# A change to a kernel

A Trainium2 kernel in raw Bass. Each change is traced through the code before it is run; then its result is given, and at the end why.

## The inputs

From the reference program:

~~~python
D_MODEL = 1024
BATCH = 1
SEQ = 128
DEPTH = 2
DEC_BATCH = 1
DEC_SEQ = 2048
PAST_LEN = 256
GRID_W = 64
N_MIXERS = 2
N_ATTN_LAYERS = (DEPTH + 1) // 2
N_MLSTM_LAYERS = DEPTH // 2
HEAD_DIM = 64
N_HEADS = D_MODEL // HEAD_DIM
N_KV_HEADS = N_HEADS // 4
GROUP = N_HEADS // N_KV_HEADS
WINDOW = 128
QBLK = 128
KWIN = QBLK + 2 * WINDOW
ROPE_BASE = 10000.0
ATTN_Q_DIM = N_HEADS * HEAD_DIM
ATTN_KV_DIM = N_KV_HEADS * HEAD_DIM
ATTN_IN_DIM = 2 * ATTN_Q_DIM + 2 * ATTN_KV_DIM
M_HEADS = 8
M_HD = D_MODEL // M_HEADS
M_DIM = M_HEADS * M_HD
M_CHUNK = 64
M_IN_DIM = 5 * M_DIM + 4 * M_HEADS
EPS = 1e-6
kernel_name = 'hybrid_dit_swa_mlstm_step'
_drawn_inputs = setup_inputs
def setup_inputs(seed: int = 0) -> dict:
    key = jax.random.key(seed)
    ks = jax.random.split(key, 24)
    def nrm(k, shape, s):
        return s * jax.random.normal(k, shape, dtype=jnp.float32)
    D = D_MODEL
    i_bias = nrm(ks[19], (N_MLSTM_LAYERS, 2, M_HEADS), 0.1)
    f_bias = 3.0 + nrm(ks[20], (N_MLSTM_LAYERS, 2, M_HEADS), 0.5)
    b_gates = jnp.stack([i_bias[:, 0], f_bias[:, 0], i_bias[:, 1], f_bias[:, 1]], axis=1).reshape(N_MLSTM_LAYERS, 4 * M_HEADS)
    return {
        'x_prompt': nrm(ks[0], (BATCH, SEQ, D), 1.0),
        'x_sample': nrm(ks[1], (DEC_BATCH, DEC_SEQ, D), 1.0),
        'cache_k': nrm(ks[2], (DEC_BATCH, N_ATTN_LAYERS, PAST_LEN, N_KV_HEADS, HEAD_DIM), 1.0),
        'cache_v': nrm(ks[3], (DEC_BATCH, N_ATTN_LAYERS, PAST_LEN, N_KV_HEADS, HEAD_DIM), 1.0),
        'state_C': nrm(ks[4], (DEC_BATCH, N_MLSTM_LAYERS, 2, M_HEADS, M_HD, M_HD), 0.5),
        'state_n': nrm(ks[5], (DEC_BATCH, N_MLSTM_LAYERS, 2, M_HEADS, M_HD), 0.5),
        'state_m': nrm(ks[6], (DEC_BATCH, N_MLSTM_LAYERS, 2, M_HEADS), 0.5),
        'c': nrm(ks[7], (DEC_BATCH, D), 1.0),
        'c_ctx': nrm(ks[8], (D,), 1.0),
        'attn_norm_w': 1.0 + nrm(ks[9], (N_ATTN_LAYERS, D), 0.02),
        'attn_ada_w': nrm(ks[10], (N_ATTN_LAYERS, D, 3 * D), 0.5 * D ** -0.5),
        'attn_ada_b': nrm(ks[11], (N_ATTN_LAYERS, 3 * D), 0.02),
        'attn_w_in': nrm(ks[12], (N_ATTN_LAYERS, D, ATTN_IN_DIM), D ** -0.5),
        'attn_sink': nrm(ks[13], (N_ATTN_LAYERS, N_HEADS), 0.5),
        'attn_w_out': nrm(ks[14], (N_ATTN_LAYERS, ATTN_Q_DIM, D), ATTN_Q_DIM ** -0.5),
        'mlstm_norm_w': 1.0 + nrm(ks[15], (N_MLSTM_LAYERS, D), 0.02),
        'mlstm_ada_w': nrm(ks[16], (N_MLSTM_LAYERS, D, 3 * D), 0.5 * D ** -0.5),
        'mlstm_ada_b': nrm(ks[17], (N_MLSTM_LAYERS, 3 * D), 0.02),
        'mlstm_w_in': nrm(ks[18], (N_MLSTM_LAYERS, D, M_IN_DIM), D ** -0.5),
        'mlstm_b_gates': b_gates,
        'mlstm_w_out': nrm(ks[21], (N_MLSTM_LAYERS, M_DIM, D), M_DIM ** -0.5),
        'final_norm_w': 1.0 + nrm(ks[22], (D,), 0.02),
    }
def setup_inputs(seed=0):
    import zlib
    import numpy as np
    out = dict(_drawn_inputs(seed))
    spreads = {}
    factors = {'state_m': 11.548,
     'attn_norm_w': 2.898,
     'attn_sink': 64.0,
     'final_norm_w': 21.443,
     'cache_k': 8.0,
     'cache_v': 8.0,
     'state_C': 3.294,
     'state_n': 3.922}
    for name, (base, spread) in spreads.items():
        noise = np.random.default_rng([zlib.crc32(name.encode()), seed]).standard_normal(out[name].shape)
        drawn = base * np.exp(spread * noise) if base else spread * noise
        out[name] = __import__('jax').numpy.asarray(drawn.astype(out[name].dtype))
    for name, factor in factors.items():
        out[name] = (out[name] * factor).astype(out[name].dtype)
    return out
~~~

## The kernel

This version passes the check below. Parts that the changes do not touch are left out, as marked.

~~~python
from contextlib import ExitStack
import concourse.bass as bass
from concourse import mybir
F32 = mybir.dt.float32
F32R = mybir.dt.float32r
BF16 = mybir.dt.bfloat16
ALU = mybir.AluOpType
ACT = mybir.ActivationFunctionType
AX = mybir.AxisListType
ds = bass.ds
P = 128
D = 1024
KT = D // P
SAMPLE = 2048
NS = SAMPLE // P
CTX = NS
NT = NS + 1
T = NT * P
PAST = 256
HD = 64
# ... lines 21 to 27 left out
NG = len(GROUPS)
KPAD = PAST
KLAT = KPAD + P
KREQ = KLAT + SAMPLE + P
KCOLS = KREQ + P
VT_LAT = KLAT // P
VT_REQ = KREQ // P
VTILES = KCOLS // P
# ... lines 36 to 51 left out
def at(n):
    return n + 1
def settle(E, eng):
    eng.sem_inc(E.s_tick, 1)
class NormTranspose:
    def __init__(self, E, ctx, layer, src, src_ready):
        nc = E.nc
        self.E, self.layer, self.src, self.src_ready = E, layer, src, src_ready
        sb = lambda n, s, d=F32: ctx.enter_context(nc.sbuf_tensor(f"{n}{layer}", s, d))
        sem = lambda n: E.semaphore(f"{n}{layer}")
# ... lines 62 to 75 left out
        self.bank = [E.bank[4:6], E.bank[6:8]]
# ... lines 77 to 82 left out
    def act_stats(self, eng, n, j):
        self.src_ready(eng, n, j)
        eng.wait_ge(self.s_tp, free(n))
        eng.activation(self.xn[j][:, :], self.src[j][:, :], ACT.Square,
                       accum_out=self.ss[:, j:j + 1]).then_inc(self.s_sq, 1)
        eng.wait_ge(self.s_sq, over(n))
        eng.wait_ge(self.s_rs, free(n))
        eng.activation(self.std[:, j:j + 1], self.ss[:, j:j + 1], ACT.Sqrt,
                       bias=self.E.eps[:, 0:1], scale=1.0 / D).then_inc(self.s_std, 1)
# ... lines 92 to 100 left out
    def pe_transpose(self, eng, n, j):
# ... lines 102 to 104 left out
        for k in range(KT):
            out = self.bank[j][k // 4][:, (k % 4) * P:(k % 4 + 1) * P]
            last = eng.transpose(out, self.xn[j][:, k * P:(k + 1) * P], self.E.ident[:, :])
        last.then_inc(self.s_tp, 1)
    def act_modulate(self, eng, n, j, cond):
        E, l = self.E, self.layer
        eng.wait_ge(self.s_tp, over(n))
        eng.wait_ge(self.s_lo, free(n))
        for k in range(4):
            last = eng.activation(self.htmp[j][:, k, :], self.bank[j][0][:, k * P:(k + 1) * P],
                                  ACT.Identity, bias=E.hshift[:, l, cond, k:k + 1],
                                  scale=E.hscale[:, l, cond, k:k + 1])
        last.then_inc(self.s_ha, 1)
    def dve_modulate(self, eng, n, j, cond):
        E, l = self.E, self.layer
        eng.wait_ge(self.s_tp, over(n))
        for k in range(4, KT):
            last = eng.tensor_scalar(self.htmp[j][:, k, :], self.bank[j][1][:, (k - 4) * P:(k - 3) * P],
# ... lines 123 to 134 left out
def phase_pre(E):
    nc = E.nc
    with ExitStack() as ctx:
        sb = lambda n, s, d=F32: ctx.enter_context(nc.sbuf_tensor(n, s, d))
        sem = lambda n: E.semaphore(n)
# ... lines 140 to 166 left out
        with nc.Block() as block:
# ... lines 168 to 305 left out
            def _(pe):
                pe.sem_inc(N.s_tp, 2)
                pe.wait_ge(s_const, 96)
                pe.transpose(vecps[:, 0:48], vecrows[:, :], E.ident[0:48, 0:48]).then_inc(s_vec, 1)
                pe.wait_ge(s_ck, 64)
                for t in range(2):
                    for h in range(NKV):
                        ins = pe.transpose(E.bank[4 + t][:, h * P:(h + 1) * P],
                                           ckr[:, t, h, :, :].rearrange("p r d -> p (r d)"), E.ident[:, :])
                    ins.then_inc(s_ckt, 1)
                pe.wait_ge(s_silu, 7)
                def turn(n):
                    layer, c = n // 6, n % 6
                    pe.wait_ge(s_row, n + 1)
                    if layer == 1:
                        pe.wait_ge(s_mod, 1)
                    for b in range(4):
                        at0 = ((c % 2) * 4 + b) * 33
                        ins = pe.transpose(modps[c // 2][:, at0:at0 + 33], mod_rows[c % 2][:, b * P:(b + 1) * P],
                                           E.ident[0:33, 0:33])
                    ins.then_inc(s_turned, 1)
                for n in range(12):
# ... lines 328 to 335 left out
                    if 1 <= c <= 4:
                        turn(n - 1)
                pe.wait_ge(s_ckc, 1)
                pair_loop(pe, lambda n, j, i, last: N.pe_transpose(pe, n, j))
class Projection:
    def __init__(self, E, ctx, tag, blocks_per_iter):
        nc = E.nc
        self.E, self.B = E, blocks_per_iter
        sb = lambda n, s, d=F32: ctx.enter_context(nc.sbuf_tensor(f"{tag}_{n}", s, d))
        sem = lambda n: E.semaphore(f"{tag}_{n}")
# ... lines 346 to 353 left out
    def sp_load(self, sp, n, pieces):
        sp.wait_ge(self.s_lo, at(n * 2))
        settle(self.E, sp)
        for c0, src in pieces:
            w = src.shape[-1]
            sp.dma_start(self.raw[:, :, c0:c0 + w], src).then_inc(self.s_raw, 16)
    def pool_hi(self, pool, n, loads):
        pool.wait_ge(self.s_raw, at(loads * 16))
        for half in range(2):
# ... lines 363 to 366 left out
            settle(self.E, pool)
            k = slice(4 * half, 4 * half + 4)
            pool.tensor_copy(self.hi[:, k, :], self.raw[:, k, :]).then_inc(self.s_hi, 1)
    def act_hi(self, act, n, loads):
        act.wait_ge(self.s_raw, at(loads * 16))
        for half in range(2):
# ... lines 373 to 376 left out
            k = slice(4 * half, 4 * half + 4)
            act.copy(self.hi[:, k, :], self.raw[:, k, :]).then_inc(self.s_hi, 1)
    def dve_lo(self, dve, n):
        for half in range(2):
            dve.wait_ge(self.s_hi, at(n * 2 + half + 1))
            k = slice(4 * half, 4 * half + 4)
            dve.tensor_tensor(self.lo[:, k, :], self.raw[:, k, :], self.hi[:, k, :],
                              ALU.subtract).then_inc(self.s_lo, 1)
    def pe_unit(self, pe, n, g, bank):
        E = self.E
        t0, t1 = GROUPS[g]
        tok = slice(t0 * P, t1 * P)
# ... lines 389 to 398 left out
def phase_attn(E):
    nc = E.nc
    SWAP = [(p + 16) % 32 for p in range(32)]
    with ExitStack() as ctx:
# ... lines 403 to 416 stand in the diff
        negm = sb("negm", [P, 2, 2])
        rsum = sb("rsum", [P, 2, 2])
# ... lines 419 to 425 stand in the diff
        (s_shuf, s_cos, s_rope, s_gth, s_release, s_kdup, s_vT, s_vS, s_kvo, s_kvst, s_ckl, s_cvl,
         s_const, s_pad, s_sin) = (sem(x) for x in (
# ... lines 428 to 438 stand in the diff
        ROPES = 3 * NG
        def kv_columns(kv):
            return [(0, w_in[:, :, ds(kv * HD + 2 * D, HD)]), (HD, w_in[:, :, ds(kv * HD + (2 * D + NKV * HD), HD)])]
# ... lines 442 to 447 stand in the diff
            return t0 * P, lat * P, (t1 - t0) * P - lat * P
        E.start_at_one()
        with nc.Block() as block:
            @block.sync
            def _(sp):
                sp.dma_start(sink[:, :], E.a["attn_sink"].partition_broadcast(P)).then_inc(s_const, 16)
                J.sp_load(sp, 0, kv_columns(0))
                def head(kv, last):
                    rope = 0
                    def load_weights(m):
                        col = (0 if kinds[m] == "q" else D) + (m - 1) // 2 * P
                        J.sp_load(sp, kv * 5 + m, [(0, w_in[:, :, ds(kv * (2 * P) + col, P)])])
                    for m, kind in enumerate(kinds):
                        if m < 4:
                            load_weights(m + 1)
                        if kind == "kv":
                            sp.wait_ge(s_S, at(kv * (2 * NU)))
                            settle(E, sp)
                            with nc.allow_non_contiguous_dma(reason="rows of one head"):
# ... lines 467 to 474 stand in the diff
                                b = rope % 2
                                if rope >= 2:
                                    sp.wait_ge(s_rope, at(kv * ROPES + rope - 1))
                                else:
# ... lines 479 to 481 left out
                        if kind == "kv":
                            sp.wait_ge(s_kvo, at(kv * 2 + 2))
                            settle(E, sp)
                            with nc.allow_non_contiguous_dma(reason="rows of one head"):
                                sp.dma_start(E.new_k[:, ds(kv * HD, HD)], kvout[:, 0, :]).then_inc(s_kvst, 16)
                                sp.dma_start(E.new_v[:, ds(kv * HD, HD)], kvout[:, 1, :]).then_inc(s_kvst, 16)
                        if kind == "g":
                            sub = m // 2 - 1
                            if sub == 1 and not last:
                                J.sp_load(sp, kv * 5 + 5, kv_columns(kv + 1))
                            sp.wait_ge(s_og, at(kv * (2 * NT) + (sub + 1) * NT))
                            sp.dma_start(E.ogT_dram[ds(kv * 2 + sub, 1), :, :].rearrange("a p t -> (a p) t"), gT[:, :]).then_inc(s_ogst, 16)
                all_heads(sp, NKV, head)
                sp.wait_ge(s_ogst, at(16 * 2 * NKV))
                sp.wait_ge(s_kvst, at(32 * NKV))
            @block.gpsimd
# ... lines 498 to 505 stand in the diff
                    for m, kind in enumerate(kinds):
# ... lines 507 to 520 stand in the diff
                        rows, dst, off = (HD, kT, KLAT) if kind == "kv" else (P, qT, 0)
                        for g in range(NG):
                            t0, wl, wc = lat_ctx(g)
                            b = rope % 2
                            if g == NG - 1:
# ... lines 526 to 528 left out
                            prod = pool.tensor_tensor(shuf[b][0:rows, 0:wl], shuf[b][0:rows, 0:wl],
                                                      cs[b][0:rows, 1, 0:wl], ALU.mult)
                            prod.then_inc(s_sin, 1)
                            pool.wait_ge(s_sin, at(kv * ROPES + rope + 1))
                            o = dst[0:rows, off + t0:off + t0 + wl]
                            pool.tensor_tensor(o, o, shuf[b][0:rows, 0:wl], ALU.add).then_inc(s_rope, 1)
# ... lines 535 to 537 left out
            def _(act):
                act.wait_ge(s_const, at(16))
                act.mul(nsink[:, :], sink[:, :], -1.0).then_inc(s_const, 1)
                with act.Fori(0, NKV) as kv:
                    for g in range(NG):
# ... lines 543 to 546 left out
                        ins = act.copy(kT[HD:P, KLAT + t0:KLAT + t0 + wl], kT[0:HD, KLAT + t0:KLAT + t0 + wl])
                        if wc:
                            act.copy(kT[HD:P, KREQ:KREQ + P], kT[0:HD, KREQ:KREQ + P]).then_inc(s_kdup, 1)
                        else:
                            ins.then_inc(s_kdup, 1)
                    act.wait_ge(s_pv, at(kv * (2 * NT)))
                    for r, (a, z) in enumerate(VGROUPS):
# ... lines 554 to 564 stand in the diff
                    act.copy(kvout[:, 0, :], E.bank[7][:, 0:HD]).then_inc(s_kvo, 1)
                    act.copy(kvout[:, 1, :], E.bank[6][:, 0:HD]).then_inc(s_kvo, 1)
                    for sub in range(2):
                        for g in range(NG):
                            t0, t1 = GROUPS[g]
# ... lines 570 to 572 left out
                            act.wait_ge(J.s_unit, at(kv * (5 * NG) + u + 1))
                            act.wait_ge(s_release, at(kv * (5 * NG) + u - 1))
                            act.activation(gth[e][:, 0:w], E.bank[u % 4][:, 0:w], ACT.Tanh, scale=0.5).then_inc(s_gth, 1)
                        base = kv * (2 * NU) + sub * NU
                        bbase = kv * (2 * NT) + sub * NT
# ... lines 578 to 607 stand in the diff
                def rope_unit(kv, rope, u, rows, dst, off, req, g):
                    t0, wl, wc = lat_ctx(g)
                    b = rope % 2
                    bank = E.bank[u % 4]
                    dve.wait_ge(J.s_unit, at(kv * (5 * NG) + u + 1))
                    dve.wait_ge(s_rope, at(kv * ROPES + (rope - 1 if rope >= 2 else 0)))
                    settle(E, dve)
                    dve.stream_shuffle(shuf[b][0:rows, 0:wl], bank[0:rows, 0:wl], SWAP).then_inc(s_shuf, 1)
                    dve.wait_ge(s_cs[b], at(kv * (16 * (8 - b)) + 16 * (rope // 2 + 1)))
                    ins = dve.tensor_tensor(dst[0:rows, off + t0:off + t0 + wl], bank[0:rows, 0:wl],
                                            cs[b][0:rows, 0, 0:wl], ALU.mult)
                    ins.then_inc(s_cos, 1)
                    if wc:
                        ins = dve.tensor_copy(dst[0:rows, req:req + P], bank[0:rows, wl:wl + P])
                    return ins
                J.dve_lo(dve, 0)
                def head(kv, last):
                    rope = 0
                    for m, kind in enumerate(kinds):
                        for g in range(NG):
# ... lines 628 to 630 left out
                            tok = slice(t0 * P, t1 * P)
                            if g == NG - 1 and m < 4:
                                J.dve_lo(dve, kv * 5 + m + 1)
                            if kind == "kv":
                                if g == 0:
                                    dve.wait_ge(s_ogst, at(kv * 32))
                                    dve.wait_ge(s_S, at(kv * (2 * NU)))
                                rope_unit(kv, rope, u, HD, kT, KLAT, KREQ, g)
                                dve.tensor_copy(gT[HD:P, tok], E.bank[u % 4][HD:P, 0:w]).then_inc(s_release, 1)
                                rope += 1
                            elif kind == "q":
                                if g == 0 and m == 3:
                                    dve.wait_ge(s_S, at(kv * (2 * NU) + NU))
                                ins = rope_unit(kv, rope, u, P, qT, 0, CTX * P, g)
                                if lat_ctx(g)[2]:
                                    ins.then_inc(s_release, 1)
                                else:
                                    dve.wait_ge(s_cos, at(kv * ROPES + rope + 1))
                                    dve.sem_inc(s_release, 1)
                                rope += 1
                            else:
# ... lines 652 to 654 left out
                                if g == 0 and m == 4:
                                    dve.wait_ge(s_ogst, at(kv * 32 + 16))
                                dve.wait_ge(s_gth, at(kv * (2 * NG) + (m // 2 - 1) * NG + g + 1))
                                dve.scalar_tensor_tensor(gT[:, tok], gth[e][:, 0:w], 1.0, E.bank[u % 4][:, 0:w],
                                                         ALU.add, ALU.mult).then_inc(s_release, 1)
# ... lines 660 to 662 left out
                        base = kv * (2 * NU) + sub * NU
                        bbase = kv * (2 * NT) + sub * NT
                        def softmax_max(w):
                            b, hh = w // 2, w % 2
                            head = kv * 4 + (2 * sub + hh)
                            dve.wait_ge(s_S, at(base + w + 1))
                            dve.tensor_reduce(mx[:, w % 2:w % 2 + 1], scores_of(w), AX.X, ALU.max).then_inc(s_mx, 1)
                            dve.wait_ge(s_mx, at(base + w + 1))
                            dve.wait_ge(s_p, at(base + (2 * b - 2 if b >= 2 else 0)))
                            dve.wait_ge(s_sarg, at(bbase + (b - 1 if b >= 2 else 0)))
                            dve.tensor_scalar(negm[:, b % 2, hh:hh + 1], mx[:, w % 2:w % 2 + 1], -(HD ** -0.5),
                                              nsink[:, ds(head, 1)], ALU.mult, ALU.min).then_inc(s_nm, 1)
                            if hh == 1:
                                dve.wait_ge(s_nm, at(base + w + 1))
# ... lines 677 to 715 stand in the diff
            def _(pe):
                pe.wait_ge(s_pad, at(4))
                with pe.Fori(0, NKV) as kv:
                    for m, kind in enumerate(kinds):
                        for g in range(NG):
# ... lines 721 to 723 left out
                            if u < 4 and m == 0:
                                pe.wait_ge(s_p, at(kv * (2 * NU)))
                            if m == 3:
                                pe.wait_ge(s_p, at(kv * (2 * NU) + NU))
                            J.pe_unit(pe, kv * 5 + m, g, E.bank[u % 4])
# ... lines 729 to 736 stand in the diff
                                    ins = pe.transpose(E.bank[4 + r][:, (t - a) * HD:(t - a + 1) * HD],
                                                       gT[HD:P, t * P:(t + 1) * P], E.ident[HD:P, HD:P])
                                ins.then_inc(s_vT, 1)
                            pe.wait_ge(s_kdup, at(kv * NG + NG))
                            pe.transpose(E.bank[7][:, 0:P], kT[:, KREQ:KREQ + P], E.ident[:, :]).then_inc(s_vT, 1)
# ... lines 742 to 744 left out
                        base = kv * (2 * NU) + sub * NU
                        bbase = kv * (2 * NT) + sub * NT
                        pe.wait_ge(s_rope, at(kv * ROPES + NG * (2 + sub)))
                        pe.wait_ge(s_release, at(kv * (5 * NG) + NG * (m + 1)))
                        if sub == 0:
                            pe.wait_ge(s_kdup, at(kv * NG + NG))
# ... lines 751 to 800 stand in the diff
    with ExitStack() as ctx:
        sb = lambda n, s, d=F32: ctx.enter_context(nc.sbuf_tensor(f"{n}_out{layer}", s, d))
        sem = lambda n: E.semaphore(f"{n}_out{layer}")
        w = sb("w", [P, KT, D])
        og = [sb(f"og{j}", [P, KT, P]) for j in range(2)]
# ... lines 806 to 811 left out
        s_og = [sem(f"og_loaded{j}") for j in range(2)]
# ... lines 813 to 830 left out
        def split_hi(act, n, j, i):
            act.wait_ge(s_og[j], i * 16 + 16)
            act.wait_ge(s_y, free(n))
            act.copy(og_hi[j][:, :, :], og[j][:, :, :]).then_inc(s_oghi, 1)
# ... lines 835 to 839 left out
        with nc.Block() as block:
            @block.sync
            def _(sp):
# ... lines 843 to 845 left out
                for s in s_st:
                    sp.sem_inc(s, 1)
                def tile(n, j, i, last):
                    sp.wait_ge(s_oglo if last_layer else s_y, free(n))
                    settle(E, sp)
                    with nc.allow_non_contiguous_dma(reason="512-byte rows"):
                        sp.dma_start(og[j][:, :, :], E.ogT_dram[:, :, ds(n * P, P)].rearrange("k p t -> p k t")).then_inc(s_og[j], 16)
                    sp.wait_ge(x_read, free(n))
                    settle(E, sp)
                    sp.wait_ge(s_st[j], i * 16 + 1)
                    settle(E, sp)
                    if last_layer:
                        src = E.x1_dram[ds(n * P, P), :]
                    else:
                        src = E.a["x_prompt"][0] if last else E.x_tile(n)
                    sp.dma_start(xb[j][:, :], src).then_inc(s_x[j], 16)
                    if last:
# ... lines 863 to 868 left out
            def _(pool):
                pool.sem_inc(s_x1, 2)
                if not last_layer:
                    pool.sem_inc(N.s_hi, 2)
                def tile(n, j, i, last):
# ... lines 874 to 880 left out
            def _(act):
                for half in range(2):
                    k = slice(4 * half, 4 * half + 4)
                    act.dma_start(w[:, k, :], w_out.rearrange("(k p) m -> p k m", p=P)[:, k, :]).then_inc(s_w[half], 16)
                if last_layer:
                    for s in (s_sq, s_std, s_oghi):
                        act.sem_inc(s, 2)
                    for k in range(KT):
                        if k % 4 == 0:
                            act.wait_ge(s_w[k // 4], 16)
                        act.copy(w_hi[:, k, :], w[:, k, :]).then_inc(s_whi, 1)
# ... lines 892 to 895 left out
                def tile(n, j, i, last):
# ... lines 897 to 899 left out
                    if not last_layer:
                        act.dma_start(E.x1_dram[ds(n * P, P), :], xb[j][:, :]).then_inc(s_st[j], 16)
# ... lines 902 to 909 left out
                    act.activation(std[:, j:j + 1], ss[:, j:j + 1], ACT.Sqrt, bias=E.eps[:, 0:1],
                                   scale=1.0 / D).then_inc(s_std, 1)
# ... lines 912 to 987 left out
ROWS = 64
# ... lines 989 to 991 left out
def phase_gates(E):
    nc = E.nc
    with ExitStack() as ctx:
        sb = lambda n, s, d=F32: ctx.enter_context(nc.sbuf_tensor(f"gt_{n}", s, d))
        sem = lambda n: E.semaphore(f"gt_{n}")
        raw, w_hi, w_lo = sb("w", [P, KT, P]), sb("w_hi", [P, KT, P], F32R), sb("w_lo", [P, KT, P], F32R)
        bias = sb("bias", [P, 1])
# ... lines 999 to 1006 left out
        with nc.Block() as block:
            @block.sync
            def _(sp):
                sp.dma_start(E.causal[:, :, :], E.a["causal_mask"]).then_inc(s_m0, 16)
                sp.wait_ge(s_zero, 4)
                with nc.allow_non_contiguous_dma(reason="gate columns and short vectors"):
# ... lines 1013 to 1023 left out
                    rows = E.rows_dram.rearrange("h c q t -> q h c t")
# ... lines 1025 to 1069 left out
            def _(act):
                act.wait_ge(s_w, 128)
                for g, (t0, t1) in enumerate(GROUPS):
# ... lines 1073 to 1075 left out
                    act.activation(nat4[:, 0:(t1 - t0) * P], E.bank[g][:, 0:(t1 - t0) * P], ACT.Identity,
                                   bias=bias[:, 0:1]).then_inc(s_nat, 1)
# ... lines 1078 to 1092 left out
            def _(dve):
# ... lines 1094 to 1145 left out
                for q in range(3):
                    dve.wait_ge(s_tr, q + 1)
                    for x in range(3):
                        n = min(8, NT - 8 * x)
                        src = E.bank[(3 * q + x) % 8][:, 0:n * ROWS].rearrange("p (c d y) -> p c d y", d=2, y=32)
                        ins = dve.tensor_copy(E.cols[:, 8 * x:8 * x + n, q, :, :], src[:, :, :, 0:MH])
                    ins.then_inc(s_col, 1)
def phase_mlstm(E):
# ... lines 1154 to 1156 left out
    with ExitStack() as ctx:
        sb = lambda n, s, d=F32: ctx.enter_context(nc.sbuf_tensor(f"m_{n}", s, d))
        sem = lambda n: E.semaphore(f"m_{n}")
        kT, qT, gT = sb("kT", [P, T]), sb("qT", [P, T]), sb("gT", [P, T])
# ... lines 1161 to 1168 left out
        den = [sb(f"den{j}", [P, 2]) for j in range(2)]
# ... lines 1170 to 1179 left out
        (s_E, s_qw, s_W, s_S, s_P, s_num, s_den, s_rec, s_part, s_hm, s_hT, s_og, s_ogst) = (sem(x) for x in (
            "exponent", "q_weighted", "weights", "scores", "products", "num_done", "den", "recip", "part",
            "h_ready", "h_turned", "gated", "stored"))
# ... lines 1183 to 1185 left out
        NU = 5 * NG
# ... lines 1187 to 1192 left out
        with nc.Block() as block:
# ... lines 1194 to 1245 left out
            def _(act):
                with act.Fori(0, MH) as h:
                    def evac(u):
# ... lines 1249 to 1251 left out
                        src = E.bank[u % 4][:, 0:w]
# ... lines 1253 to 1294 left out
                    for s in range(NT + 1):
# ... lines 1296 to 1300 left out
                        if c >= 0:
                            act.wait_ge(s_rec, at(h * NT + c + 1))
                            act.wait_ge(s_hm, at(h * NT + max(c - 1, 0)))
                            act.activation(part[c % 2][:, :], num_bank(c)[:, 0:MHD], ACT.Copy,
                                           scale=rec[c % 2][:, 0:1]).then_inc(s_part, 1)
# ... lines 1306 to 1456 left out
def build(nc, a, outs):
    E = Env()
    E.nc, E.a = nc, a
    (E.out_prompt, E.out_sample, new_k, new_v, E.new_C, E.new_n, E.new_m) = outs
    E.out_prompt = E.out_prompt[0]
    E.out_sample = E.out_sample[0]
    E.new_k = new_k[0, 0].rearrange("s h d -> s (h d)")
    E.new_v = new_v[0, 0].rearrange("s h d -> s (h d)")
    E.cache_v = a["cache_v"][0, 0].rearrange("(t p) h d -> p t (h d)", p=P)
    E.x_tile = lambda n: a["x_sample"][0, ds(n * P, P), :] if not isinstance(n, int) else a["x_sample"][0, n * P:(n + 1) * P, :]
    dram = lambda n, s: nc.dram_tensor(n, s, F32, kind="Internal").ap()
    E.gates_dram = dram("gate_rows", [2, 2, D])
    E.ckt_dram = dram("cached_keys_turned", [P, NKV * PAST])
    E.ogT_dram = dram("gated_output", [KT, P, T])
    E.x1_dram = dram("layer0_output", [T, D])
    E.rows_dram = dram("gate_rows_mlstm", [MH, NT, 4, P])
    E.decay_dram = dram("decays", [2, MH, NT])
    with ExitStack() as ctx:
        sb = lambda n, s, d=F32: ctx.enter_context(nc.sbuf_tensor(n, s, d))
        E.s_tick = ctx.enter_context(nc.semaphore("tick"))
# ... lines 1477 to 1480 left out
        E.semaphore = semaphore
# ... lines 1482 to 1485 left out
        E.start_at_one = start_at_one
# ... lines 1487 to 1491 left out
        E.PS = ctx.enter_context(nc.psum_tensor("psum", [P, 8, 512], F32))
        E.bank = [E.PS[:, b, :] for b in range(8)]
        E.ident = sb("ident", [P, P])
        E.eps = sb("eps", [P, 1])
        E.one = sb("one", [P, 1])
        E.hscale = sb("hscale", [P, 2, 2, KT])
        E.hshift = sb("hshift", [P, 2, 2, KT])
        with ExitStack() as c1:
            E.h_hi = c1.enter_context(nc.sbuf_tensor("h_hi", [P, KT, T], F32R))
            E.h_lo = c1.enter_context(nc.sbuf_tensor("h_lo", [P, KT, T], F32R))
            with ExitStack() as c2:
                E.wmask = c2.enter_context(nc.sbuf_tensor("wmask", [P, 3, 3 * P], BF16))
                E.identb = c2.enter_context(nc.sbuf_tensor("identb", [P, P], BF16))
# ... lines 1505 to 1553 left out
~~~

## The check

Each version is built for the chip and then run in the instruction-level simulator with its race detector on. The run must end, and the outputs must be finite and agree with the reference within bounds. A version can fail by a data race, a semaphore race, a deadlock, NaN or inf, wrong values, a read of memory that it has not written, or a refusal by the build. The simulator fills memory that was never written with NaN and refuses most reads of bytes that still belong to an earlier tile.

## Change 1, to the kernel above

~~~diff
--- before.py
+++ after.py
@@ -403,14 +403,14 @@
         sb = lambda n, s, d=F32: ctx.enter_context(nc.sbuf_tensor(n, s, d))
         sem = lambda n: E.semaphore(n)
         kT = sb("kT", [P, KCOLS])
-        vS = sb("vS", [P, VTILES, 2, HD])
+        vS = sb("vS", [P, VTILES, HD])
         qT = sb("qT", [P, T])
         gT = sb("gT", [P, T])
         cs = [sb(f"cs{b}", [P, 2, 512]) for b in range(2)]
         shuf = [sb(f"shuf{b}", [P, 512]) for b in range(2)]
         prob = [sb(f"prob{b}", [P, 640]) for b in range(4)]
         gth = prob[0:2]
-        probT = [sb(f"probT{b}", [P, 5, 2, P]) for b in range(2)]
+        probT = [sb(f"probT{b}", [P, 2, 5, P]) for b in range(2)]
         sink = sb("sink", [P, NHEAD])
         nsink = sb("nsink", [P, NHEAD])
         mx = sb("mx", [P, 2])
@@ -419,7 +419,7 @@
         sarg = sb("sarg", [P, 2, 2])
         esink = sb("esink", [P, 2, 2])
         den = sb("den", [P, 2, 2])
-        rden = sb("rden", [P, 2, 2])
+        rden = sb("rden", [P, 2, 2, HD])
         kvout = sb("kvout", [P, 2, HD])
         J = Projection(E, ctx, "attn", 5)
         s_cs = [sem(f"rotary_loaded{b}") for b in range(2)]
@@ -428,11 +428,10 @@
             "shuffled", "times_cos", "rotated", "gate_tanh", "proj_bank_free", "k_doubled",
             "v_turned", "v_stored", "kv_out_ready", "kv_out_stored", "cached_k_loaded", "cached_v_loaded",
             "sink_loaded", "pads_zero", "times_sin"))
-        s_pTc2 = sem("probsT_last_ready")
-        (s_S, s_mx, s_nm, s_p, s_pn, s_pT, s_pTc, s_pv, s_sarg, s_es, s_den, s_rd, s_og, s_ogst) = (
-            sem(x) for x in ("scores", "row_max", "neg_max", "probs", "probs_normalised", "probs_turned",
-                             "probsT_ready", "pv_done", "sink_minus_max", "sink_exp", "denominator", "recip_den",
-                             "o_gated", "o_stored"))
+        (s_S, s_mx, s_nm, s_p, s_pT, s_pTA, s_pTB, s_pv, s_sarg, s_es, s_den, s_rd, s_R, s_gr, s_og, s_ogst) = (
+            sem(x) for x in ("scores", "row_max", "neg_max", "probs", "probs_turned", "probsT_first_ready",
+                             "probsT_second_ready", "pv_done", "sink_minus_max", "sink_exp", "denominator", "recip_den",
+                             "recip_spread", "gate_over_den", "o_gated", "o_stored"))
         w_in = E.a["attn_w_in"][0].rearrange("(k p) m -> p k m", p=P)
         NU = 2 * NT
         kinds = ["kv", "q", "g", "q", "g"]
@@ -442,6 +441,10 @@
         def scores_of(w):
             pair = E.PS[:, 2 * (w % 2):2 * (w % 2) + 2, :].rearrange("p a n -> p (a n)")
             return pair[:, 256:896] if w // 2 < CTX else pair[:, 512:512 + P]
+        def weighted(b):
+            return E.bank[6][:, (b % 4) * P:(b % 4 + 1) * P]
+        def spread(b):
+            return E.bank[7][:, (2 + b % 2) * P:(3 + b % 2) * P]
         def lat_ctx(g):
             t0, t1 = GROUPS[g]
             lat = min(t1, NS) - t0
@@ -467,8 +470,7 @@
                                 sp.dma_start(kT[:, 0:PAST], E.ckt_dram[:, ds(kv * PAST, PAST)]).then_inc(s_ckl, 16)
                                 sp.wait_ge(s_pv, at(kv * (2 * NT)))
                                 settle(E, sp)
-                                for copy in range(2):
-                                    sp.dma_start(vS[:, 0:2, copy, :], E.cache_v[:, :, ds(kv * HD, HD)]).then_inc(s_cvl, 16)
+                                sp.dma_start(vS[:, 0:2, :], E.cache_v[:, :, ds(kv * HD, HD)]).then_inc(s_cvl, 16)
                         if kind != "g":
                             for g in range(NG):
                                 t0, wl, wc = lat_ctx(g)
@@ -498,8 +500,8 @@
             def _(pool):
                 pool.memset(kT[:, KPAD:KPAD + P], 0.0).then_inc(s_pad, 1)
                 pool.memset(kT[:, KREQ - P:KREQ], 0.0).then_inc(s_pad, 1)
-                pool.memset(vS[:, KPAD // P, :, :], 0.0).then_inc(s_pad, 1)
-                pool.memset(vS[:, KREQ // P - 1, :, :], 0.0).then_inc(s_pad, 1)
+                pool.memset(vS[:, KPAD // P, :], 0.0).then_inc(s_pad, 1)
+                pool.memset(vS[:, KREQ // P - 1, :], 0.0).then_inc(s_pad, 1)
                 J.pool_hi(pool, 0, 2)
                 def head(kv, last):
                     rope = 0
@@ -507,14 +509,6 @@
                         if kind == "g":
                             if m < 4:
                                 J.pool_hi(pool, kv * 5 + m + 1, kv * 6 + m + 3)
-                            base = kv * (2 * NU) + (m // 2 - 1) * NU
-                            bbase = kv * (2 * NT) + (m // 2 - 1) * NT
-                            for w in range(NU):
-                                b, hh = w // 2, w % 2
-                                pool.wait_ge(s_rd, at(bbase + b + 1))
-                                settle(E, pool)
-                                x = prob[w % 4][:, 0:(640 if b < CTX else P)]
-                                pool.tensor_scalar(x, x, rden[:, b % 2, hh:hh + 1], None, ALU.mult).then_inc(s_pn, 1)
                             if m == 4 and not last:
                                 J.pool_hi(pool, kv * 5 + 5, kv * 6 + 8)
                             continue
@@ -554,11 +548,10 @@
                         act.wait_ge(s_vT, at(kv * 4 + r + 1))
                         n_lat = min(z, NS) - a
                         src = E.bank[4 + r][:, 0:(z - a) * HD].rearrange("p (t d) -> p t d", d=HD)
-                        twice = lambda x, n: x.unsqueeze(2).to_broadcast([P, n, 2, HD])
                         if n_lat:
-                            ins = act.copy(vS[:, VT_LAT + a:VT_LAT + a + n_lat, :, :], twice(src[:, 0:n_lat, :], n_lat))
+                            ins = act.copy(vS[:, VT_LAT + a:VT_LAT + a + n_lat, :], src[:, 0:n_lat, :])
                         if z > NS:
-                            ins = act.copy(vS[:, VT_REQ:VT_REQ + 1, :, :], twice(src[:, CTX - a:CTX - a + 1, :], 1))
+                            ins = act.copy(vS[:, VT_REQ:VT_REQ + 1, :], src[:, CTX - a:CTX - a + 1, :])
                         ins.then_inc(s_vS, 1)
                     act.wait_ge(s_kvst, at(kv * 32))
                     act.wait_ge(s_vT, at(kv * 4 + 4))
@@ -578,30 +571,30 @@
                         def sink_exp(b):
                             act.wait_ge(s_sarg, at(bbase + b + 1))
                             act.activation(esink[:, b % 2, :], sarg[:, b % 2, :], ACT.Exp).then_inc(s_es, 1)
-                        def pT_copy(w):
-                            b, hh = w // 2, w % 2
-                            act.wait_ge(s_pT, at(base + w + 1))
+                        def turned_second(b):
+                            act.wait_ge(s_pT, at(base + 2 * b + 2))
+                            act.wait_ge(s_pv, at(bbase + (b - 1 if b >= 2 else 0)))
+                            n = 4 if b < CTX else 1
+                            ins = act.copy(probT[b % 2][:, 1, 0:n, :],
+                                           E.bank[5][:, 0:n * P].rearrange("p (t q) -> p t q", t=n))
                             if b < CTX:
-                                act.wait_ge(s_pv, at(bbase + (b - 1 if b >= 2 else 0)))
-                                act.copy(probT[b % 2][:, 3:5, hh, :],
-                                         E.bank[5][:, 0:2 * P].rearrange("p (t q) -> p t q", t=2)).then_inc(s_pTc2, 1)
-                            else:
-                                act.sem_inc(s_pTc2, 1)
-                        for s in range(NU + 3):
-                            if s < NU:
-                                w = s
-                                b, hh = w // 2, w % 2
-                                act.wait_ge(s_nm, at(base + w + 1))
-                                act.wait_ge(s_pT, at(base + (w - 3 if w >= 4 else 0)))
-                                act.wait_ge(s_den, at(bbase + (b - 1 if b >= 2 else 0)))
-                                n = 640 if b < CTX else P
-                                act.activation(prob[w % 4][:, 0:n], scores_of(w), ACT.Exp,
-                                               bias=negm[:, b % 2, hh:hh + 1], scale=HD ** -0.5,
-                                               accum_out=rsum[:, b % 2, hh:hh + 1]).then_inc(s_p, 1)
-                                if hh == 1:
-                                    sink_exp(b)
-                            if s >= 3:
-                                pT_copy(s - 3)
+                                ins = act.copy(probT[b % 2][:, :, 4, :],
+                                               E.bank[7][:, 0:2 * P].rearrange("p (h q) -> p h q", h=2))
+                            ins.then_inc(s_pTB, 1)
+                        for s in range(NT + 1):
+                            if s < NT:
+                                b, n = s, 640 if s < CTX else P
+                                for hh in range(2):
+                                    w = 2 * b + hh
+                                    act.wait_ge(s_nm, at(base + w + 1))
+                                    act.wait_ge(s_pT, at(base + (w - 3 if w >= 4 else 0)))
+                                    act.wait_ge(s_den, at(bbase + (b - 1 if b >= 2 else 0)))
+                                    act.activation(prob[w % 4][:, 0:n], scores_of(w), ACT.Exp,
+                                                   bias=negm[:, b % 2, hh:hh + 1], scale=HD ** -0.5,
+                                                   accum_out=rsum[:, b % 2, hh:hh + 1]).then_inc(s_p, 1)
+                                sink_exp(b)
+                            if s >= 1:
+                                turned_second(s - 1)
             @block.vector
             def _(dve):
                 dve.wait_ge(s_const, at(17))
@@ -677,39 +670,38 @@
                                 dve.wait_ge(s_es, at(bbase + (b - 1 if b >= 2 else 0)))
                                 dve.tensor_tensor(sarg[:, b % 2, :], negm[:, b % 2, :],
                                                   sink[:, ds(kv * 4 + 2 * sub, 2)], ALU.add).then_inc(s_sarg, 1)
-                        def pT_copy(w):
-                            b, hh = w // 2, w % 2
-                            dve.wait_ge(s_pT, at(base + w + 1))
+                        def turned_first(b):
+                            dve.wait_ge(s_pT, at(base + 2 * b + 1))
                             dve.wait_ge(s_pv, at(bbase + (b - 1 if b >= 2 else 0)))
-                            n = 3 if b < CTX else 1
-                            dve.tensor_copy(probT[b % 2][:, 0:n, hh, :],
-                                            E.bank[4][:, 0:n * P].rearrange("p (t q) -> p t q", t=n)).then_inc(s_pTc, 1)
+                            n = 4 if b < CTX else 1
+                            dve.tensor_copy(probT[b % 2][:, 0, 0:n, :],
+                                            E.bank[4][:, 0:n * P].rearrange("p (t q) -> p t q", t=n)).then_inc(s_pTA, 1)
                         def denominators(b):
                             p = b % 2
                             dve.wait_ge(s_p, at(base + 2 * b + 2))
                             dve.wait_ge(s_es, at(bbase + b + 1))
                             dve.tensor_tensor(den[:, p, :], rsum[:, p, :], esink[:, p, :], ALU.add).then_inc(s_den, 1)
                             dve.wait_ge(s_den, at(bbase + b + 1))
-                            dve.wait_ge(s_pn, at(base + (2 * b - 2 if b >= 2 else 0)))
-                            dve.reciprocal(rden[:, p, :], den[:, p, :]).then_inc(s_rd, 1)
+                            dve.wait_ge(s_R, at(bbase + (b - 1 if b >= 2 else 0)))
+                            dve.reciprocal(rden[:, p, :, :], den[:, p, :].unsqueeze(2).to_broadcast([P, 2, HD])).then_inc(s_rd, 1)
                         def gate(b):
+                            g = gT[:, b * P:(b + 1) * P]
+                            dve.wait_ge(s_R, at(bbase + b + 1))
+                            dve.scalar_tensor_tensor(g, spread(b), 0.5, g, ALU.mult, ALU.mult).then_inc(s_gr, 1)
                             dve.wait_ge(s_pv, at(bbase + b + 1))
-                            for hh in range(2):
-                                g = gT[HD * hh:HD * hh + HD, b * P:(b + 1) * P]
-                                ins = dve.scalar_tensor_tensor(
-                                    g, E.bank[6 + b % 2][HD * hh:HD * hh + HD, hh * P:(hh + 1) * P], 0.5, g,
-                                    ALU.mult, ALU.mult)
-                            ins.then_inc(s_og, 1)
-                        for s in range(NU + 5):
-                            if s < NU:
-                                softmax_max(s)
-                            if s >= 2 and s % 2 == 0 and (s - 2) // 2 < NT:
-                                denominators((s - 2) // 2)
-                            if 3 <= s < NU + 3:
-                                pT_copy(s - 3)
-                            if s >= 6 and s % 2 == 0:
-                                gate((s - 6) // 2)
-                            if s == NU + 3 and m == 4 and not last:
+                            dve.wait_ge(s_gr, at(bbase + b + 1))
+                            dve.tensor_tensor(g, weighted(b), g, ALU.mult).then_inc(s_og, 1)
+                        for s in range(NT + 2):
+                            if 1 <= s < NT + 1:
+                                denominators(s - 1)
+                            if s < NT:
+                                softmax_max(2 * s)
+                                softmax_max(2 * s + 1)
+                            if 1 <= s < NT + 1:
+                                turned_first(s - 1)
+                            if s >= 2:
+                                gate(s - 2)
+                            if s == NT and m == 4 and not last:
                                 J.dve_lo(dve, kv * 5 + 5)
                 all_heads(dve, NKV, head)
             @block.tensor
@@ -729,8 +721,8 @@
                         if kind == "kv":
                             pe.wait_ge(s_release, at(kv * (5 * NG) + NG))
                             pe.wait_ge(s_og, at(kv * (2 * NT)))
-                            pe.wait_ge(s_pTc, at(kv * (2 * NU)))
-                            pe.wait_ge(s_pTc2, at(kv * (2 * NU)))
+                            pe.wait_ge(s_pTA, at(kv * (2 * NT)))
+                            pe.wait_ge(s_pTB, at(kv * (2 * NT)))
                             settle(E, pe)
                             for r, (a, z) in enumerate(VGROUPS):
                                 for t in range(a, z):
@@ -751,50 +743,57 @@
                             pe.wait_ge(s_vS, at(kv * 3 + 3))
                             pe.wait_ge(s_kvo, at(kv * 2 + 2))
                             pe.wait_ge(s_ckl, at(kv * 16 + 16))
-                            pe.wait_ge(s_cvl, at(kv * 32 + 32))
-                        def scores(w):
-                            b, hh = w // 2, w % 2
-                            if w >= 2:
-                                pe.wait_ge(s_p, at(base + w - 1))
-                            r = slice(HD * hh, HD * hh + HD)
-                            q = qT[r, b * P:(b + 1) * P]
-                            s0, s1 = E.bank[2 * (w % 2)], E.bank[2 * (w % 2) + 1]
+                            pe.wait_ge(s_cvl, at(kv * 16 + 16))
+                        def scores(b):
+                            if b >= 1:
+                                pe.wait_ge(s_p, at(base + 2 * b))
+                            rows = [slice(HD * hh, HD * hh + HD) for hh in range(2)]
+                            q = [qT[r, b * P:(b + 1) * P] for r in rows]
                             if b == CTX:
-                                pe.matmul(s1[:, 0:P], q, kT[r, KREQ:KREQ + P], start=True, stop=True).then_inc(s_S, 1)
+                                for hh, r in enumerate(rows):
+                                    pe.matmul(E.bank[2 * hh + 1][:, 0:P], q[hh], kT[r, KREQ:KREQ + P],
+                                              start=True, stop=True).then_inc(s_S, 1)
                                 return
                             mask = 0 if b == 0 else 2 if b == NS - 1 else 1
                             k0 = KLAT + (b - 1) * P
-                            pe.matmul(s0[:, 256:512], q, kT[r, 0:PAST], start=True, stop=True)
-                            pe.matmul(s1[:, 0:3 * P], q, kT[r, k0:k0 + 3 * P], start=True, stop=False)
-                            pe.matmul(s1[:, 0:3 * P], E.identb[:, :], E.wmask[:, mask, :], start=False,
-                                      stop=True).then_inc(s_S, 1)
-                        def turn(w):
-                            b = w // 2
-                            pe.wait_ge(s_pn, at(base + w + 1))
-                            if w >= 1:
-                                pe.wait_ge(s_pTc, at(base + w))
-                                pe.wait_ge(s_pTc2, at(base + w))
-                            for t in range(5 if b < CTX else 1):
-                                out = E.bank[4 + t // 3][:, (t % 3) * P:(t % 3 + 1) * P]
-                                ins = pe.transpose(out, prob[w % 4][:, t * P:(t + 1) * P], E.ident[:, :])
-                            ins.then_inc(s_pT, 1)
+                            for hh, r in enumerate(rows):
+                                pe.matmul(E.bank[2 * hh][:, 256:512], q[hh], kT[r, 0:PAST], start=True, stop=True)
+                            for hh, r in enumerate(rows):
+                                pe.matmul(E.bank[2 * hh + 1][:, 0:3 * P], q[hh], kT[r, k0:k0 + 3 * P], start=True, stop=False)
+                            for hh in range(2):
+                                pe.matmul(E.bank[2 * hh + 1][:, 0:3 * P], E.identb[:, :], E.wmask[:, mask, :], start=False,
+                                          stop=True).then_inc(s_S, 1)
+                        def turn(b):
+                            pe.wait_ge(s_pTA, at(bbase + b))
+                            pe.wait_ge(s_pTB, at(bbase + b))
+                            for hh in range(2):
+                                w = 2 * b + hh
+                                pe.wait_ge(s_p, at(base + w + 1))
+                                for t in range(5 if b < CTX else 1):
+                                    out = E.bank[4 + hh][:, t * P:(t + 1) * P] if t < 4 else E.bank[7][:, hh * P:(hh + 1) * P]
+                                    ins = pe.transpose(out, prob[w % 4][:, t * P:(t + 1) * P], E.ident[:, :])
+                                ins.then_inc(s_pT, 1)
+                            pe.wait_ge(s_rd, at(bbase + b + 1))
+                            pe.wait_ge(s_gr, at(bbase + (b - 1 if b >= 2 else 0)))
+                            pe.transpose(spread(b), rden[:, b % 2, :, :].rearrange("p h d -> p (h d)"),
+                                         E.ident[:, :]).then_inc(s_R, 1)
                         def pv(b):
-                            pe.wait_ge(s_pTc, at(base + 2 * b + 2))
-                            pe.wait_ge(s_pTc2, at(base + 2 * b + 2))
-                            pe.wait_ge(s_og, at(bbase + (b - 1 if b >= 2 else 0)))
+                            pe.wait_ge(s_pTA, at(bbase + b + 1))
+                            pe.wait_ge(s_pTB, at(bbase + b + 1))
+                            pe.wait_ge(s_og, at(bbase + (b - 3 if b >= 4 else 0)))
                             tiles = [0, 1] + [VT_LAT + b + x for x in (-1, 0, 1)] if b < CTX else [VT_REQ]
                             for t, v in enumerate(tiles):
-                                ins = pe.matmul(E.bank[6 + b % 2][:, 0:2 * P], vS[:, v, :, :].rearrange("p a d -> p (a d)"),
-                                                probT[b % 2][:, t, :, :].rearrange("p h q -> p (h q)"),
-                                                start=(t == 0), stop=(t == len(tiles) - 1))
+                                for hh in range(2):
+                                    ins = pe.matmul(weighted(b)[HD * hh:HD * hh + HD, :], vS[:, v, :], probT[b % 2][:, hh, t, :],
+                                                    start=(t == 0), stop=(t == len(tiles) - 1))
                             ins.then_inc(s_pv, 1)
-                        for s in range(NU + 4):
-                            if s < NU:
+                        for s in range(NT + 2):
+                            if s < NT:
                                 scores(s)
-                            if s >= 5 and s % 2 == 1:
-                                pv((s - 5) // 2)
-                            if 3 <= s < NU + 3:
-                                turn(s - 3)
+                            if 1 <= s < NT + 1:
+                                turn(s - 1)
+                            if s >= 2:
+                                pv(s - 2)
 def phase_out(E, layer):
     nc = E.nc
     last_layer = layer == 1
~~~

### Trace

1. Hunks in order.
- `vS` becomes [P, VTILES, HD]; `probT` becomes [P, 2, 5, P]; `rden` becomes [P, 2, 2, HD].
- `s_pn`, `s_pTc`, `s_pTc2` go; `s_pTA`, `s_pTB`, `s_R`, `s_gr` come.
- `weighted(b)` is bank 6, columns (b%4)·128; `spread(b)` is bank 7, columns (2+b%2)·128.
- SP loads cached V once; pool memsets follow the new `vS`; the pool normalising loop goes.
- ACT: single V copy; `turned_second(b)` reads bank 5 and bank 7 columns 0:256; loop over NT+1.
- DVE: `turned_first` reads bank 4; broadcast reciprocal; `gate` reads `spread(b)` (bank 7), then `weighted(b)` (bank 6); loop over NT+2.
- PE: `scores`, `turn`, `pv` work per block; `turn` writes banks 4, 5, 7; `pv` writes bank 6.

2. Counts. NT = 17, NU = 34. `s_cvl` gets one DMA of 16 per head, and PE waits for `kv * 16 + 16`: consistent. `s_pTA`, `s_pTB`, `s_R`, `s_gr`, `s_og`, `s_pv` each get 17 per sub, 34 per head, matching `bbase = kv * (2 * NT) + sub * NT`. `s_S`, `s_p`, `s_pT` each get two per block, 34 per sub, matching `base`. Whether `E.start_at_one()` covers the new semaphores lies in lines left out. Space shrinks: `vS` halves, `rden` grows to 1 KiB per partition.

3. Operands. Transposes write fp32 PSUM within one bank: bank 4+hh columns 0:512, bank 7 columns hh·128. The `rden` view is [128, 128], so `spread(b)` holds head 0 on partitions 0:64 and head 1 on 64:128, queries along the free axis, matching `g`. Each `gate` instruction has one PSUM input. The `pv` outputs start at partitions 0 and 64, each with `start=True` at t = 0. The Trainium skill, page "PSUM — Partial Sum Buffer", states that the first-matmul flag clears bits only over the quadrants written, and groups in different quadrants are independent. Quadrants 0–1 and 2–3 are disjoint, so both sums accumulate properly.

4. Removed pool loop. It carried the `s_rd` wait and the `s_pn` increment. `turn` now waits `s_p` at `base + w + 1` before reading `prob[w % 4]`. `rden[:, p]` reuse is guarded by `s_R` at `bbase + b - 1`, the transpose of block b−2. ACT rewrites `prob[w % 4]` after `s_pT` at `base + w - 3`. All three hazards have their line.

5. Liveness. Orders per trip s: PE scores(s), turn(s−1), pv(s−2); ACT exp(2s), exp(2s+1), sink_exp(s), turned_second(s−1); DVE denominators(s−1), max(2s), max(2s+1), turned_first(s−1), gate(s−2).
Trip 0: scores(0), maxes, exps, sink_exp(0). Trip 1: scores(1) needs `s_p` 2, met; denominators(0) gives `s_rd` 1; turn(0) gives `s_pT` 2, `s_R` 1. Trip 2: scores(2) needs `s_p` 4, met in ACT trip 1; turn(1) needs `s_pTA` 1, `s_pTB` 1 from trip 1, and `s_rd` 2 from the head of DVE trip 2. pv(0) follows; gate(0) needs `s_R` 1 and `s_pv` 1. Trip 9: turn(8) needs `s_gr` 7, from gate(6) in DVE trip 8. Trip 18: pv(16), gate(16). Every wait points to an earlier trip or an earlier place in the same trip; no cycle forms.

6. `probT[b % 2]`. DVE writes [:, 0, 0:4]; ACT writes [:, 1, 0:4] and [:, :, 4]: disjoint. Both wait `s_pv` at b−1 before overwriting; `pv(b)` waits both ready counts at b+1. ACT's `s_pTB` rides on its last copy, and the ACT queue is strict FIFO. For b = 16 only t = 0 is written and read. Closed at byte level.

7. Bank 7, first sharing. `turn(0)` increments `s_pT` to 2 on the transpose into `E.bank[7][:, 128:256]`, then issues `pe.transpose(spread(0), ...)` into bank 7 columns 256:384 after waits on `s_rd` and `s_gr` only. ACT's `turned_second(0)` waits `s_pT` at 2 and `s_pv`, then reads `E.bank[7][:, 0:2 * P]`. Does anything order this read against the write of `spread(0)`? ACT waits on no `s_R`; PE waits on `s_pTB` only in `turn(1)`. Both cover all 128 partitions. Indirectly: exp(2), exp(3) precede the read and need `s_nm`, which rests on scores(1), issued before turn(0). That gives no order. The page cited in step 3 states that two engines on one bank and quadrant collide even on disjoint columns, and that guards must go by bank, not by address. The pair is unordered at kv = 0, sub = 0, b = 0.

8. Bank 7, further sharing. `gate(0)` reads `spread(0)` after `s_R` 1, in DVE trip 2. `turn(1)` writes bank 7 columns 0:256 and `spread(1)` at 384:512. `gate(0)` follows `turned_first(1)`, which waits `s_pT` at 3, only the first head of turn(1). The second head's write to columns 128:256 and `spread(1)` are free to overlap the read: `s_gr` for b = 1 waits at `bbase + 0`. ACT's `turned_second(1)` read of bank 7 is also unordered with DVE's read, and reads against reads collide as well. This recurs every block.

9. Bank 6. `gate(b)` reads `weighted(b)` after `s_pv` b+1; `pv(b+1)` writes the next 128 columns of the same bank and waits `s_og` only at b−2. For b = 4: pv(5) needs `s_og` 2 while gate(4) reads. The version before the change alternated banks 6 and 7 with `s_og` at b−1, which kept reader and writer on different banks. That separation is gone: a third unordered pair.

10. Scores. Head 0 uses partitions 0:64 and banks 0, 1; head 1 uses 64:128 and banks 2, 3, so different row tiles write different banks. `s_p` at 2b frees all four banks. `s_S` count 2b+1 fires before the mask matmul into bank 3, while DVE reads banks 0, 1 only. No conflict there.

11. Values. The max includes the sink through `nsink`, so probabilities stay at most 1 and the denominator at least 1. The output is weighted · (spread · 0.5 · g), the same product as before.

12. Weighing. Counts, liveness, operands and values hold on the printed lines. The faults are bank conflicts with no ordering semaphore on any schedule: first ACT's bank 7 read against the `spread(0)` transpose (step 7), then steps 8 and 9. All lie on disjoint columns, so the remaining doubt is whether the detector judges by bank; the Trainium skill does not say. The forecast is a PSUM bank conflict in the first attention block.

Verdict before the run: it fails with a data race (chance of passing: 17 in 100).

### Result

The version failed with a data race.

~~~text
PsumBankConflict: PSUM bank conflict (core 0): Activation READ(psum) and the earlier PE WRITE(psum) both use PSUM bank 7, partitions 0-31, and nothing orders them: the earlier instruction is PE instruction #674 and engine Activation is only synchronized with PE instructions through #673.
Prior Instruction I-5389 :  PE Matmult wait:S[gate_over_den]>=R[PE_tmp_5014] out=[dt.float32@psum_set+3840:[[4096, 128], [1, 128]]] in=[dt.float32@ident_set:[[128, 128], [1, 128]], dt.float32@rden_set:[[256, 128], [1, 128]]] start_tensor_calc=True stop_tensor_calc=True is_transpose=True tile_size=(128, 128) tile_position=(0, 0)  update:S[recip_spread]++1
Current Instruction I-1474 : ACT TensorCopy out=[dt.float32@probT0_set+512:[[1280, 128], [640, 2], [1, 128]]] in=[dt.float32@psum_set+3584:[[4096, 128], [1, 256]]]  update:S[probsT_second_ready]++1
~~~

## Trying a fix

Step 7 found this: PE #674 is the `spread(0)` transpose (`psum_set+3840`, `recip_spread`), and Activation, synchronized through #673, reads `psum_set+3584` in `turned_second(0)`. Bank 7 needs one chain of PE, DVE, ACT and PE; bank 6 of step 9 needs `s_og` for every earlier block.

~~~diff
--- before.py
+++ after.py
@@ -574,4 +574,5 @@
                         def turned_second(b):
                             act.wait_ge(s_pT, at(base + 2 * b + 2))
+                            act.wait_ge(s_gr, at(bbase + b + 1))
                             act.wait_ge(s_pv, at(bbase + (b - 1 if b >= 2 else 0)))
                             n = 4 if b < CTX else 1
@@ -685,8 +686,10 @@
                             dve.wait_ge(s_R, at(bbase + (b - 1 if b >= 2 else 0)))
                             dve.reciprocal(rden[:, p, :, :], den[:, p, :].unsqueeze(2).to_broadcast([P, 2, HD])).then_inc(s_rd, 1)
-                        def gate(b):
+                        def gate_over_den(b):
                             g = gT[:, b * P:(b + 1) * P]
                             dve.wait_ge(s_R, at(bbase + b + 1))
                             dve.scalar_tensor_tensor(g, spread(b), 0.5, g, ALU.mult, ALU.mult).then_inc(s_gr, 1)
+                        def gate(b):
+                            g = gT[:, b * P:(b + 1) * P]
                             dve.wait_ge(s_pv, at(bbase + b + 1))
                             dve.wait_ge(s_gr, at(bbase + b + 1))
@@ -700,4 +703,5 @@
                             if 1 <= s < NT + 1:
                                 turned_first(s - 1)
+                                gate_over_den(s - 1)
                             if s >= 2:
                                 gate(s - 2)
@@ -781,5 +785,5 @@
                             pe.wait_ge(s_pTA, at(bbase + b + 1))
                             pe.wait_ge(s_pTB, at(bbase + b + 1))
-                            pe.wait_ge(s_og, at(bbase + (b - 3 if b >= 4 else 0)))
+                            pe.wait_ge(s_og, at(bbase + b))
                             tiles = [0, 1] + [VT_LAT + b + x for x in (-1, 0, 1)] if b < CTX else [VT_REQ]
                             for t, v in enumerate(tiles):
~~~

Bank 7 now passes from `spread(b)` through `s_R` to DVE, through `s_gr` to ACT, and through `s_pTB` to `turn(b + 1)`. Bank 6 passes between `pv` and `gate` through `s_pv` and `s_og`. Counts and space stay the same. The new waits point to work in the same trip that waits on none of them, or to an earlier trip, so no deadlock is expected. A value or detector fault behind the first remains the main risk. Chance of passing: 82 in 100.

The patched version passed the check.

The run confirms that both banks' orders satisfy the detector; the patched version was not run on a chip. It cures the fault and gives up the overlap of DVE's `spread(b)` read with all of ACT's copying, bank 5 included; the wait could stand before the bank 7 copy. The cause's "needs `s_og` for every earlier block" is false: only `pv(16)` lacked an order, against `gate(15)`. No run tested that hunk alone.

## Why change 1 failed

The rule comes from the message and from the Trainium skill, page "PSUM — Partial Sum Buffer": two engines on one bank and quadrant need an order, even on disjoint columns.

Before the change ACT read turned probabilities from bank 5 alone, and in the block loop bank 7 held only odd blocks' results, guarded by `s_pv` and `s_og`.

By that page, a chip would raise `PSUM_COLLISION` and mostly return wrong read data when the two accesses overlap.

The trace in hindsight. Step 7 decided it. Three statements are false. Step 7, "waits on `s_pTB` only in `turn(1)`": `turn(0)` waits it at `bbase + 0` and `pv(0)` at `bbase + 1`; neither orders the pair. Step 8, "recurs every block": `turned_second(16)` skips bank 7, and no `turn(17)` follows `gate(16)`. Step 9, "pv(5) needs `s_og` 2 while gate(4) reads": `pv(5)` follows `turn(6)`, which waits `s_rd` at `bbase + 7`, raised by `denominators(6)` in DVE trip 7, after `gate(4)` in trip 6. That wait orders the bank 6 pair for b up to 14; only `gate(15)` against `pv(16)` is unordered, since no `turn` precedes `pv(16)` in trip 18. Step 12 repeats the fault of step 9 without that limit.

The message settles step 12's doubt: the detector judges by bank. Step 2 rested on left-out lines for `start_at_one()`; the failing run got past the first `gate_over_den` wait, so that semaphore likely starts at one. The conflicts of step 8, and that of step 9 at b = 15 alone, follow from the code; no run reported them, since the failing run stopped earlier and the patched version orders both.

To carry over. When a change packs several results into column ranges of one PSUM bank, list every PE write and every ACT or DVE access of that bank, quadrant by quadrant. Check that any two of them in one quadrant by different engines are ordered, directly or through other waits as `s_rd` does for bank 6, and that this includes an ACT read against a DVE read.
